# A change to a kernel

A Trainium2 kernel in Tile for eight cores. Each change is traced through the code before it is run; then its result is given, and at the end why.

## The inputs

From the reference program:

~~~python
D_MODEL = 1024
BATCH = 1
SEQ = 2048
DEPTH = 1
D_INNER = 2 * D_MODEL
GLA_WIDTH = D_INNER // 2
MLSTM_WIDTH = D_INNER - GLA_WIDTH
GLA_HEADS = 4
GLA_KEY_WIDTH = GLA_WIDTH // 2
GLA_DK = GLA_KEY_WIDTH // GLA_HEADS
GLA_DV = GLA_WIDTH // GLA_HEADS
GLA_GATE_RANK = 16
GLA_GATE_TAU = 16.0
MLSTM_HEADS = 4
MLSTM_DH = MLSTM_WIDTH // MLSTM_HEADS
QKV_BLOCK = 4
QKV_NBLOCKS = MLSTM_WIDTH // QKV_BLOCK
CONV_WIDTH = 4
CHUNK = 64
EPS = 1e-6
SPLIT_SIZES = (GLA_KEY_WIDTH, GLA_KEY_WIDTH, GLA_WIDTH, GLA_WIDTH, GLA_GATE_RANK, MLSTM_WIDTH, MLSTM_WIDTH)
PROJ_WIDTH = sum(SPLIT_SIZES)
kernel_name = "hymba_style_gla_mlstm_hybrid"
_first_inputs = setup_float32
_narrow_inputs = setup_float32
~~~

The reference program's inputs, by name, type and shape, before any split over the cores:

~~~text
x: bfloat16 [1, 2048, 1024]
norm_g: bfloat16 [1024]
w_in: bfloat16 [1024, 5136]
w_gla_gate_up: bfloat16 [16, 512]
b_gla_gate: bfloat16 [512]
gla_norm_g: bfloat16 [4, 256]
conv_w: bfloat16 [4, 1024]
conv_b: bfloat16 [1024]
w_q_m: bfloat16 [256, 4, 4]
w_k_m: bfloat16 [256, 4, 4]
w_v_m: bfloat16 [256, 4, 4]
w_igate: bfloat16 [3072, 4]
b_igate: bfloat16 [4]
w_fgate: bfloat16 [3072, 4]
b_fgate: bfloat16 [4]
mlstm_norm_g: bfloat16 [4, 256]
mlstm_skip: bfloat16 [1024]
w_out: bfloat16 [2048, 1024]
final_norm_g: bfloat16 [1024]
~~~

## The kernel

This version passes the check below. Parts that the changes do not touch are left out, as marked.

~~~python
import contextlib
import numpy as np
import concourse.bass as bass
import concourse.tile as tile
from concourse import mybir
from concourse.libnrt import (
    PhysicalAddress,
    get_dma_mask_from_physical,
    logical_to_physical_core_id,
)
BF = mybir.dt.bfloat16
F32 = mybir.dt.float32
I32 = mybir.dt.int32
ACT = mybir.ActivationFunctionType
OP = mybir.AluOpType
POOL = mybir.EngineType.Pool
GROUPS = [list(range(8))]
T = 1024
NT = 8
EPS = 1e-6
def input_shard_spec():
    return {}
# ... lines 23 to 43 left out
def kernel(tc: tile.TileContext, ins: dict, outs: list) -> None:
# ... lines 45 to 57 left out
    with st:
        P = st.enter_context(tc.sbuf_pool(name="persist", bufs=1))
        W = st.enter_context(tc.sbuf_pool(name="work", bufs=2))
        J = st.enter_context(tc.sbuf_pool(name="junkp", bufs=1))
# ... lines 62 to 65 left out
        PA = ps1.enter_context(tc.psum_pool(name="pa", bufs=4))
        PB = ps1.enter_context(tc.psum_pool(name="pb", bufs=4))
        def bank(dt=F32):
            return PA.tile([128, 512 if dt == F32 else 1024], dt, tag="bank", name="bank")
        def fill(dt=F32):
            return PB.tile([128, 512 if dt == F32 else 1024], dt, tag="fill", name="fill")
        grecv = P.tile([128, 8, 16], F32, name="grecv")
        recvS = P.tile([128, 770], BF, name="recvS")
        orecv = [P.tile([128, 2, 8, 64], BF, name=f"orecv{r}") for r in range(4)]
        xp = [X4.tile([128, 2, 1024], BF, tag="x4", name=f"x{i}") for i in range(2)]
        uT = P.tile([128, 8 * T], BF, name="uT")
        uv = uT[:].rearrange("p (n a k t) -> p n a k t", n=2, a=2, k=8)
        def u512(k, n):
            return uv[:, n, :, k, :]
        def u128(k, t):
            return uv[:, t // 4, (t // 2) % 2, k, (t % 2) * 128 : (t % 2 + 1) * 128]
        wbuf = P.tile([128, 8192], BF, name="wbuf")
        wouts = P.tile([128, 16, 1024], BF, name="wouts")
        own_u = [wouts[:, 4 + 2 * p : 6 + 2 * p, :].rearrange("p a (k t) -> p (a k) t", k=4) for p in range(2)]
        srcs4 = [wouts[:, 4 - 4 * z : 8 - 4 * z, :].rearrange("p r t -> p (r t)").rearrange("p (a k t) -> p a k t", a=2, k=8)
                 for z in range(2)]
        rem = [wouts[:, 2 * p : 2 * p + 2, :].rearrange("p a t -> p (a t)") for p in range(2)]
        yrecv = [wbuf[:].rearrange("p (r d) -> p r d", r=8), uT[:].rearrange("p (r d) -> p r d", r=8)]
        cc = st.enter_context(
            tc.collective(
                replica_groups=GROUPS,
                shared_outs=[grecv[:], recvS[:]] + [o[:] for o in orecv] + [wbuf[:], uT[:], wouts[:, 0:4, :]],
                sems=16,
            )
# ... lines 95 to 99 left out
        ident = P.tile([128, 256], F32, name="ident")
        s.dma_start(out=ident[:], in_=common_d[:, 0:256])
        vecb = P.tile([128, 25], BF, name="vecb")
        s.dma_start(out=vecb[:, 0:8], in_=ins["norm_g"][:].rearrange("(t p) -> p t", p=128))
        halo = T2.tile([3, 1024], BF, tag="t2", name="halo")
        s.dma_start(out=halo[:], in_=x[bass.ds(hf * 1021, 3), :])
        htab = P.tile([128, 9], F32, name="htab_s")
        s.dma_start(out=htab[:], in_=half_d[bass.ds(hf * 128, 128), :])
        def wload(wt, off, n):
            sy.dma_start(out=wt, in_=w_in[:, bass.ds(off, n)].rearrange("(k p) n -> p k n", p=128))
        wxm = P.tile([128, 8, 256], BF, name="wxm")
        wload(wxm[:], 3088 + h * 256, 256)
        ctab = P.tile([128, common_np.shape[1] - 256], F32, name="ctab_s")
# ... lines 113 to 116 left out
        bd4 = P.tile([128, 6, 4], BF, name="bd4")
# ... lines 118 to 124 left out
        wvr = wbuf[:, 0:2176].rearrange("p (k n) -> p k n", k=8)
        wk = wbuf[:, 2176:3200].rearrange("p (k n) -> p k n", k=8)
        wzg = wbuf[:, 3200:5248].rearrange("p (k n) -> p k n", k=8)
        wzm = wbuf[:, 5248:7296].rearrange("p (k n) -> p k n", k=8)
        v.memset(wbuf[:, 7296:8192], 0.0)
        wq = T2.tile([128, 8, 128], BF, tag="t2", name="wq")
        wload(wq[:], h * 128, 128)
        wg4 = P.tile([128, 2, 2, 3, 4], BF, name="wg4")
        for gi, nm in enumerate(("w_igate", "w_fgate")):
# ... lines 134 to 145 left out
        bg = P.tile([128, 2], BF, name="bg")
        for gi, nm in enumerate(("b_igate", "b_fgate")):
            sy.dma_start(out=bg[:, gi : gi + 1], in_=ins[nm][bass.ds(h, 1)].partition_broadcast(128))
        wup = P.tile([16, 128], BF, name="wup")
        sy.dma_start(out=wup[:], in_=ins["w_gla_gate_up"][:, bass.ds(h * 128, 128)])
        fg = P.tile([128, 1024], BF, name="fg")
        def load_late():
            wload(wvr[:, :, 256:272], 3072, 16)
            wload(wvr[:, :, 0:256], 1024 + h * 256, 256)
            wload(wk, 512 + h * 128, 128)
        def load_late2():
            for wt, off in ((wzg, 2048), (wzm, 4112)):
                g.dma_start(out=wt, in_=w_in[:, bass.ds(off + h * 256, 256)].rearrange("(k p) n -> p k n", p=128))
            g.dma_start(out=ctab[:], in_=common_d[:, 256:])
            g.dma_start(out=fg[:], in_=ins["final_norm_g"][:].partition_broadcast(128))
        def load_wouts():
            for q in range(4):
                sy.dma_start(out=wouts[:, q * 4 : q * 4 + 4, :],
                             in_=w_out[q * 512 : (q + 1) * 512, :].rearrange("(k p) n -> p k n", p=128))
        trif = ctab[:, 0:128]
# ... lines 166 to 172 left out
        idb = P.tile([128, 128], BF, name="idb")
        v.tensor_copy(out=idb[:], in_=idf)
        trii = trif.bitcast(I32)
        epsb = P.tile([128, 1], F32, name="epsb")
        v.memset(epsb[:], EPS)
        oneb = P.tile([128, 1], F32, name="oneb")
        v.memset(oneb[:], 1.0)
        zero1 = P.tile([128, 1], F32, name="zero1")
        v.memset(zero1[:], 0.0)
        lnq = P.tile([128, 1], F32, name="lnq")
        v.memset(lnq[:], -0.5 * float(np.log(128.0)))
        nhalf = P.tile([128, 4], F32, name="nhalf")
        v.memset(nhalf[:], -0.5)
        warm = P.tile([128, 1], F32, name="warm")
        s.activation(warm[:], oneb[:], ACT.Sqrt)
        vec = P.tile([128, 25], F32, name="vec")
        v.tensor_copy(out=vec[:, 0:8], in_=vecb[:, 0:8])
        ssq = P.tile([128, 9], F32, name="ssq")
        rstd = P.tile([128, 9], F32, name="rstd")
        hT = P.tile([128, 8, 3], BF, name="hT")
        def rms_stats(dst, src, n, t):
            junk = J.tile([128, 1024], BF, tag=f"junk{t % 2}", name="junk")
            if t % 2 == 0:
                s.activation(junk[0:n, :], src, ACT.Square, scale=1.0 / 32, accum_out=dst)
            else:
                v.scalar_tensor_tensor(out=junk[0:n, :], in0=src, scalar=1.0 / 1024, in1=src,
                                       op0=OP.mult, op1=OP.mult, accum_out=dst)
        def rsq(d):
            g.tensor_tensor(out=d, in0=d, in1=nhalf[0 : d.shape[0], 0 : d.shape[1]], op=OP.pow)
        def rstd_of(dst, src, n=128):
            s.activation(dst, src, ACT.Sqrt, bias=epsb[0:n, :])
            v.reciprocal(out=dst, in_=dst)
        def transposes(p):
            tw = [fill(BF), fill(BF)]
            for kk in range(2):
                for k2 in range(4):
                    for t in range(2):
                        pe.transpose(tw[kk][:, k2 * 256 + t * 128 : k2 * 256 + (t + 1) * 128],
                                     xp[p][:, t, (kk * 4 + k2) * 128 : (kk * 4 + k2 + 1) * 128], idb[:])
            return tw
        def tr_ev(p, tw):
            for k2 in range(4):
                for kk in range(2):
                    k = kk * 4 + k2
                    dst = own_u[p][:, k, :]
                    src = tw[kk][:, k2 * 256 : (k2 + 1) * 256]
                    if kk == 0:
                        s.activation(dst, src, ACT.Copy, scale=vec[:, k : k + 1])
                    else:
                        v.tensor_scalar(out=dst, in0=src, scalar1=vec[:, k : k + 1], scalar2=None, op0=OP.mult)
        own_f = [wouts[:, 4 + 2 * p : 6 + 2 * p, :].rearrange("p a t -> p (a t)") for p in range(2)]
        def share():
            for arm in tc.SwitchCoreId([POOL], n=512):
                rk = arm.logical % 8
                b0 = arm.logical - rk
                me, to = [logical_to_physical_core_id((b0 + i) % 128, arm.node_id_4, trn_type="TRN2") for i in (rk, rk ^ (4 if rk % 2 else 2))]
                pa = PhysicalAddress.from_phys(to)
                for p in range(2):
                    cc.remote_dma(rem[p], own_f[p], remote_sem=cc.sems[14 + p], pid=pa.pnc, routing_id=arm.pa.rid,
                                  dma_engine_mask=get_dma_mask_from_physical(me, to))
                for p in range(2):
                    cc.wait_inc(cc.sems[14 + p], bin(get_dma_mask_from_physical(to, me)).count("1"), acquire=[rem[p]])
        xmT = [P.tile([128, 3 + T], BF, name=f"xmT{t}") for t in range(2)]
        cT = P.tile([128, 2, T], BF, name="cT")
        def stats(p):
            for t in range(2):
                rms_stats(ssq[:, 2 * p + t : 2 * p + t + 1], xp[p][:, t, :], 128, t)
        def norm_x(p):
            rstd_of(rstd[:, 2 * p : 2 * p + 2], ssq[:, 2 * p : 2 * p + 2])
            for t in range(2):
                v.tensor_scalar(out=xp[p][:, t, :], in0=xp[p][:, t, :], scalar1=rstd[:, 2 * p + t : 2 * p + t + 1],
                                scalar2=None, op0=OP.mult)
        def xm_ev(t, off, bk):
            dst = xmT[t][:, bass.ds(off + 3, 512)]
            if t == 0:
                s.copy(dst, bk[:])
            else:
                v.tensor_copy(out=dst, in_=bk[:])
        man = tc.manual_schedule(engines={mybir.EngineType.PE, mybir.EngineType.Activation, mybir.EngineType.DVE, POOL})
        man.__enter__()
        hn = T2.tile([3, 1024], BF, tag="t2", name="hn")
        stats(0)
        norm_x(0)
        stats(1)
        def spin(n):
            bk = bank()
            for _ in range(n):
                pe.matmul(bk[:], wbuf[:, 7296:7424], wbuf[:, 7424:7936], start=True, stop=True)
        spin(11)
        t0 = transposes(0)
        spin(4)
        norm_x(1)
        tr_ev(0, t0)
        tr_ev(1, transposes(1))
        share()
        g.dma_start(out=uT[:, bass.ds(4096 - hl * 4096, 4096)], in_=wouts[:, 0:4, :].rearrange("p a t -> p (a t)"))
        v.memset(wbuf[:, 0:3200:152], 0.0)
        load_late()
        sy.dma_start(out=uT[:, bass.ds(hl * 4096, 4096)], in_=wouts[:, 4:8, :].rearrange("p a t -> p (a t)"))
        load_late2()
        def xm_mm(t, srcs):
            bk = bank()
            for a in range(2):
                for k in range(8):
                    pe.matmul(bk[:, a * 256 : (a + 1) * 256], wxm[:, k, t * 128 : (t + 1) * 128],
                              srcs[a][:, k * 256 : (k + 1) * 256], start=(k == 0), stop=(k == 7))
            return bk
        xl = [xm_mm(t, own_f) for t in range(2)]
        for t in range(2):
            xm_ev(t, hl * 512, xl[t])
        vg = P.tile([128, NT, 272], BF, name="vg")
        hoff = [hl * 512, 512 - hl * 512]
        toff = [hl * 4, 4 - hl * 4]
        def vr_step(z, t):
            vr_ev(z, t, vr_mm(z, t))
        def vr_mm(z, t):
            tw = fill()
            for k in range(8):
                pe.matmul(tw[:, 0:272], srcs4[z][:, t // 2, k, (t % 2) * 128 : (t % 2 + 1) * 128], wvr[:, k, :],
                          start=(k == 0), stop=(k == 7))
            return tw
        def vr_ev(z, t, tw, eng=None):
            dst = vg[:, bass.ds(toff[z] + t, 1), :]
            src = tw[:, 0:272].unsqueeze(1)
            if t % 2 == 0 or eng:
                s.copy(dst, src)
            else:
                v.tensor_copy(out=dst, in_=src)
        qraw = T2.tile([128, T], BF, tag="t2", name="qraw")
        ke = T2.tile([128, T], BF, tag="t2", name="ke")
        kg = P.tile([128, T], BF, name="kg")
        szT = P.tile([128, 4, T], BF, name="szT")
        items = [(wt, 0, "r", dst, z) for wt, dst in ((wq[:], qraw), (wk, kg)) for z in range(2)]
        for n in range(2):
            items += [(wzg if c < 2 else wzm, (c % 2) * 128, "z" if n == 0 or c < 2 else "s", szT[:, c, :], n)
                      for c in range(4)]
        state = {"i": 0, "k": 0, "bk": None, "pend": [], "fill": fill, "ev": 0}
        def ev_one():
            bk, kind, dst, n = state["pend"].pop(0)
            sl = bass.ds(hoff[n], 512) if kind == "r" else slice(n * 512, (n + 1) * 512)
            if kind == "r":
                state["ev"] += 1
                if state["ev"] % 2:
                    s.copy(dst[:, sl], bk[:])
                else:
                    v.tensor_copy(out=dst[:, sl], in_=bk[:])
            elif kind == "s":
                s.activation(dst[:, sl], bk[:], ACT.Silu)
            else:
                state["ev"] += 1
                if state["ev"] % 2:
                    s.copy(dst[:, sl], bk[:])
                else:
                    v.tensor_copy(out=dst[:, sl], in_=bk[:])
        def F(m):
            while m > 0 and state["i"] < len(items):
                wt, col, kind, dst, n = items[state["i"]]
                if state["k"] == 0:
                    state["bk"] = state["fill"]()
                k = state["k"]
                pe.matmul(state["bk"][:], wt[:, k, col : col + 128],
                          srcs4[n][:, :, k, :] if kind == "r" else u512(k, n),
                          start=(k == 0), stop=(k == 7))
                state["k"] += 1
                m -= 1
                if state["k"] == 8:
                    state["pend"].append((state["bk"], kind, dst, n))
                    state["k"] = 0
                    state["i"] += 1
        rms_stats(ssq[0:3, 8:9], halo[:], 3, 0)
        rstd_of(rstd[0:3, 8:9], ssq[0:3, 8:9], 3)
        v.tensor_scalar(out=hn[:], in0=halo[:], scalar1=rstd[0:3, 8:9], scalar2=flag[0:3, :],
                        op0=OP.mult, op1=OP.mult)
        s.activation(warm[:], oneb[:], ACT.Silu)
        F(8)
        ev_one()
        hb = fill(BF)
        for k in range(8):
            pe.transpose(hb[:, k * 4 : k * 4 + 3], hn[:, k * 128 : (k + 1) * 128], idb[0:3, 0:3])
        v.tensor_tensor(out=hT[:], in0=hb[:, 0:32].rearrange("p (k c) -> p k c", c=4)[:, :, 0:3],
                        in1=vec[:, 0:8].unsqueeze(2).to_broadcast([128, 8, 3]), op=OP.mult)
        v.tensor_copy(out=vec[:, 8:18], in_=vecb[:, 8:18])
        dg = P.tile([128, 2, 4, 128], BF, name="dg")
        for t in range(2):
            for k in range(4):
                v.tensor_scalar(out=dg[:, t, k, :], in0=idb[:], scalar1=vec[:, 8 + t * 4 + k : 9 + t * 4 + k],
                                scalar2=None, op0=OP.mult)
        bd = P.tile([128, 6, 128], BF, name="bd")
        for q in range(6):
            v.tensor_tensor(
                out=bd[:, q, :].rearrange("p (n e) -> p n e", e=4),
                in0=blkf.rearrange("p (n e) -> p n e", e=4),
                in1=bd4[:, q, :].unsqueeze(1).to_broadcast([128, 32, 4]), op=OP.mult)
        xr = {1: xm_mm(1, rem)}
        hps = fill()
# ... lines 368 to 376 left out
        def conv(n, t):
# ... lines 378 to 382 left out
            else:
                bk = F4.tile([128, 512], F32, tag="f4", name="cv")
# ... lines 385 to 395 left out
        bdt = T2.tile([128, 1024], BF, tag="t2", name="bdt")
        s.copy(bdt[:, 0:768], bdt_ps[:, 0:768])
        conv(1, 1)
        conv(0, 0)
        conv(1, 0)
        tw0 = vr_mm(0, 0)
        vr_ev(0, 0, tw0)
        conv(0, 1)
        s.activation(warm[:], oneb[:], ACT.Softplus)
        v.tensor_copy(out=vec[:, 18:25], in_=vecb[:, 18:25])
        nbg = P.tile([128, 1], F32, name="nbg")
        v.tensor_scalar(out=nbg[:], in0=vecb[:, 24:25], scalar1=-1.0, scalar2=None, op0=OP.mult)
        def bdq(q):
            return bdt[:, q * 128 : (q + 1) * 128]
        wg_ps = fill()
        for t in range(2):
            pe.matmul(wg_ps[:, t * 8 : t * 8 + 8], bdq(t), wg4[:, :, t, 0, :], start=True, stop=False)
            pe.matmul(wg_ps[:, t * 8 : t * 8 + 8], bdq(2 + t), wg4[:, :, t, 1, :], start=False, stop=True)
            pe.matmul(wg_ps[:, 16 + t * 8 : 24 + t * 8], bdq(4 + t), wg4[:, :, t, 2, :], start=True, stop=True)
        for t in range(2):
            pe.matmul(wg_ps[:, 128 + t * 128 : 256 + t * 128], bdq(2 + t), bdq(t), start=True, stop=True)
        wgc = P.tile([128, 32], BF, name="wgc")
        v.tensor_copy(out=wgc[:], in_=wg_ps[:, 0:32])
        kq = P.tile([128, 2, 128], BF, name="kq")
        v.tensor_scalar(out=kq[:].rearrange("p t c -> p (t c)"), in0=wg_ps[:, 128:384], scalar1=1.0 / 16,
                        scalar2=None, op0=OP.mult)
        vr_step(0, 1)
        gps = bank()
        for c in range(NT):
            gsl = gps[:, c * 8 : c * 8 + 8]
            for t in range(2):
                pe.matmul(gsl, cT[:, t, c * 128 : (c + 1) * 128], wgc[:, t * 8 : t * 8 + 8], start=(t == 0), stop=False)
            for t in range(2):
                pe.matmul(gsl, xmT[t][:, 3 + c * 128 : 3 + (c + 1) * 128], wgc[:, 16 + t * 8 : 24 + t * 8],
                          start=False, stop=(t == 1))
        gpart = P.tile([128, 4, 2, 8, 2], F32, name="gpart")
        for a in range(2):
            v.tensor_copy(out=gpart[:, :, a, :, :],
                          in_=gps[:, 0:64].rearrange("p (c q e) -> p e c q", c=8, q=2))
        inc = cc.remote_dma_broadcast_einops(
            grecv[:], gpart[:].rearrange("p e a c q -> p (e a c q)"), remote_sem=cc.sems[0],
            rearrange="R p (S q) -> S p R q", sizes={"q": 16})
        cc.wait_inc(cc.sems[0], inc, acquire=[grecv[:]])
        vm = P.tile([128, NT, 257], BF, name="vm")
        g.memset(vm[:, :, 256:257], 1.0)
        stg = J.tile([128, 8, 128], BF, tag="junk0", name="stg")
        g.memset(stg[:], 0.0)
        sc = X4.tile([128, 2, T], BF, tag="x4", name="sc")
        for c in range(2):
            g.tensor_scalar(out=sc[:, c, :], in0=cT[:, c, :], scalar1=vec[:, 18 + c : 19 + c], scalar2=None, op0=OP.mult)
        def vm_step(t2):
            bk = fill()
            for t in (0, 1):
                tt = t2 * 2 + t
                for c in range(2):
                    pe.matmul(bk[:, t * 256 + c * 128 : t * 256 + (c + 1) * 128],
                              xmT[c][:, 3 + tt * 128 : 3 + (tt + 1) * 128], bd[:, 4 + c, :], start=True, stop=True)
            s.copy(vm[:, t2 * 2 : t2 * 2 + 2, 0:256], bk[:].rearrange("p (t e) -> p t e", t=2))
        for t in range(4):
            vm_step(t)
        vr_step(0, 2)
        vr_step(0, 3)
        vr_step(1, 0)
        vr_step(1, 1)
        tw2 = vr_mm(1, 2)
        gsum = P.tile([128, 2, 8, 2], F32, name="gsum")
        v.tensor_reduce(out=gsum[:].rearrange("p a c q -> p (a c q)"),
                        in_=grecv[:].rearrange("p (e a) j -> p (a j) e", a=2),
                        axis=mybir.AxisListType.X, op=OP.add)
        ia = P.tile([128, 16], F32, name="ia")
        lm = P.tile([128, 16], F32, name="lm")
        gsv = gsum[:].rearrange("p a c q -> p (a c) q")
        v.tensor_scalar(out=lm[:], in0=gsv[:, :, 1], scalar1=bg[:, 1:2], scalar2=None, op0=OP.add)
        v.tensor_scalar(out=ia[:], in0=gsv[:, :, 0], scalar1=bg[:, 0:1], scalar2=None, op0=OP.add)
        s.activation(lm[:], lm[:], ACT.Softplus, scale=-1.0)
        vr_ev(1, 2, tw2)
        bps = bank()
        pe.matmul(bps[:, 0:16], trif, lm[:], start=True, stop=True)
        pe.matmul(bps[:, 16:32], onesf, lm[:], start=True, stop=True)
        vr_ev(1, 3, vr_mm(1, 3), True)
        tot = P.tile([128, 16], F32, name="tot")
        v.tensor_copy(out=tot[:], in_=bps[:, 16:32])
        inc_ = P.tile([128, 16], F32, name="inc_")
        v.tensor_tensor_scan(out=inc_[:], data0=tot[:], data1=zero1[:].to_broadcast([128, 16]), initial=0.0,
                             op0=OP.add, op1=OP.add)
        Bt = P.tile([128, 16], F32, name="Bt")
        v.tensor_tensor(out=inc_[:], in0=inc_[:], in1=tot[:], op=OP.subtract)
        v.tensor_tensor(out=Bt[:], in0=bps[:, 0:16], in1=inc_[:], op=OP.add)
        gt = P.tile([128, 16], F32, name="gt")
        v.tensor_tensor(out=gt[:], in0=ia[:], in1=Bt[:], op=OP.add)
        gtp = bank()
        pe.transpose(gtp[0:16, 0:128], gt[:], idf)
        rps = bank(BF)
        for t in range(NT):
            pe.transpose(rps[0:16, t * 128 : (t + 1) * 128], vg[:, t, 256:272], idb[:])
        F(4)
        cm = P.tile([16, 128], F32, name="cm")
        gT = P.tile([16, 128], F32, name="gT")
        v.tensor_copy(out=gT[:], in_=gtp[0:16, 0:128])
        v.tensor_tensor_scan(out=cm[:], data0=gT[:], data1=gT[:], initial=-1e30, op0=OP.max, op1=OP.max)
        dgm = P.tile([16, 16], F32, name="dgm")
        v.tensor_scalar(out=dgm[:], in0=idf[0:16, 0:16], scalar1=cm[:, 127:128], scalar2=None, op0=OP.mult)
        rT = T2.tile([16, T], BF, tag="t2", name="rT")
        v.tensor_copy(out=rT[:], in_=rps[0:16, :])
        cps = bank()
        pe.matmul(cps[0:16, 0:16], onesf[0:16, 0:16], dgm[:], start=True, stop=True)
        L = F4.tile([128, T], F32, tag="f4", name="L")
        Sp = F4.tile([128, T], F32, tag="f4", name="Sp")
        for n in range(2):
            sl = slice(n * 512, (n + 1) * 512)
            zp = bank()
            pe.matmul(zp[:], wup[:], rT[:, sl], start=True, stop=True)
            s.activation(L[:, sl], zp[:], ACT.Softplus, scale=-1.0, bias=nbg[:])
        s.activation(warm[:], oneb[:], ACT.Exp)
        F(8)
        state["ev"] = 2
        ev_one()
        def scan(n):
            sl = slice(n * 512, (n + 1) * 512)
            v.tensor_tensor_scan(out=Sp[:, sl], data0=L[:, sl], data1=zero1[:].to_broadcast([128, 512]),
                                 initial=0.0 if n == 0 else Sp[:, 511:512], op0=OP.add, op1=OP.add)
        off = P.tile([16, 16], F32, name="off")
        v.tensor_tensor(out=off[:], in0=cps[0:16, 0:16], in1=cmask, op=OP.add)
        om = P.tile([16, 1], F32, name="om")
        v.tensor_reduce(out=om[:], in_=off[:], axis=mybir.AxisListType.X, op=OP.max)
        Mx = P.tile([16, 128], F32, name="Mx")
        v.tensor_scalar(out=Mx[:], in0=cm[:], scalar1=om[:], scalar2=0.0, op0=OP.max, op1=OP.max)
        mtp = bank()
        pe.transpose(mtp[:, 0:16], Mx[:], idf[0:16, 0:16])
        pe.matmul(mtp[:, 16:17], sel7, Mx[:, 127:128], start=True, stop=True)
        mb = [bank(), bank()]
        for c in range(8):
            pe.matmul(mb[c // 4][:, (c % 4) * 128 : (c % 4 + 1) * 128],
                      htab[0:16, 1 + c : 2 + c].to_broadcast([16, 128]), Mx[:], start=True, stop=True)
        scan(0)
        scan(1)
        state["ev"] = 2
        nM = F4.tile([128, 8, 128], F32, tag="f4", name="nM")
        for n in range(2):
            s.copy(nM[:, n * 4 : n * 4 + 4, :].rearrange("p c t -> p (c t)"), mb[n][:])
        F(8)
        mt = P.tile([128, 16], F32, name="mt")
        v.tensor_tensor(out=mt[:], in0=mtp[:, 0:16], in1=Bt[:], op=OP.subtract)
        Mp = P.tile([128, 9], F32, name="Mp")
        v.tensor_scalar(out=Mp[:, 0:1], in0=mtp[:, 16:17], scalar1=flag, scalar2=None, op0=OP.mult)
        Sp3 = Sp[:].rearrange("p (c t) -> p c t", t=128)
        rf = P.tile([128, 9], F32, name="rf")
        v.tensor_copy(out=rf[:, 0:8], in_=Sp3[:, :, 63])
        v.tensor_copy(out=rf[:, 8:9], in_=Sp[:, T - 1 : T])
        eg2 = P.tile([128, 16], F32, name="eg2")
        v.tensor_tensor(out=eg2[:, 0:8], in0=rf[:, 0:8], in1=rf[:, 1:9], op=OP.subtract)
        v.tensor_scalar(out=eg2[:, 8:16], in0=rf[:, 0:8], scalar1=-1.0, scalar2=None, op0=OP.mult)
        df = F4.tile([128, T], F32, tag="f4", name="df")
        v.tensor_tensor(out=df[:].rearrange("p (c t) -> p c t", t=128), in0=Sp3,
                        in1=rf[:, 0:8].unsqueeze(2).to_broadcast([128, 8, 128]), op=OP.subtract)
        s.activation(ke[:], df[:], ACT.Exp, scale=1.0 / 16)
        s.activation(eg2[:], eg2[:], ACT.Exp, scale=1.0 / 16)
        state["ev"] = 2
        ev_one()
        F(4)
        eg = eg2[:, 0:8]
        injg = eg2[:, 8:16]
        v.tensor_copy(out=Mp[:, 1:9], in_=nM[:, :, 127])
        def own(name, src):
            d = P.tile([128, 8], F32, name=name + "d")
            o = P.tile([128, 8], F32, name=name)
            v.tensor_tensor(out=d[:], in0=src[:, 8:16], in1=src[:, 0:8], op=OP.subtract)
            v.scalar_tensor_tensor(out=o[:], in0=d[:], scalar=flag, in1=src[:, 0:8], op0=OP.mult, op1=OP.add)
            return o
        gow = own("gow", gt)
        mow = own("mow", mt)
        mex = P.tile([128, 3, 8], F32, name="mex")
        v.tensor_tensor(out=mex[:, 0, :], in0=gow[:], in1=Mp[:, 1:9], op=OP.subtract)
        v.tensor_tensor(out=mex[:, 1, :], in0=Mp[:, 0:8], in1=Mp[:, 1:9], op=OP.subtract)
        v.tensor_scalar(out=mex[:, 2, :], in0=mow[:], scalar1=-2.0,
                        scalar2=float(np.log(EPS)), op0=OP.mult, op1=OP.add)
        s.activation(mex[:], mex[:], ACT.Exp)
        wkx = mex[:, 0, :]
        dec = mex[:, 1, :]
        enm = mex[:, 2, :]
        wi = F4.tile([128, 8, 128], F32, tag="f4", name="wi")
        g.tensor_tensor(out=wi[:], in0=nM[:], in1=Mp[:, 0:8].unsqueeze(2).to_broadcast([128, 8, 128]), op=OP.subtract)
        state["ev"] = 2
        ev_one()
        v.memset(wouts[:, 0:16:4, 0:1], 0.0)
        load_wouts()
        v.tensor_tensor(out=kg[:], in0=kg[:], in1=ke[:], op=OP.mult)
        ktk = T2.tile([128, T], BF, tag="t2", name="ktk")
        E = F4.tile([128, 8, 128], F32, tag="f4", name="E")
        def e_step(e):
            v.scalar_tensor_tensor(out=E[:, e, :], in0=nM[:, e, :], scalar=gow[:, e : e + 1], in1=pbias,
                                   op0=OP.subtract, op1=OP.max)
        for e in range(4):
            e_step(e)
        kps = bank(BF)
        for c in range(8):
            pe.transpose(kps[:, c * 128 : (c + 1) * 128], kg[:, c * 128 : (c + 1) * 128], idb[:])
        s.copy(ktk[:], kps[:])
        Q = P.tile([128, 2, 256], F32, name="Q")
        Rb = P.tile([128, 8, 256], BF, name="Rb")
        sendS = P.tile([128, 770], BF, name="sendS")
        C = P.tile([128, 2, 2, 257], F32, name="C")
        Cb = P.tile([128, 8, 2, 257], BF, name="Cb")
        def km_step(c):
            bk = bank()
            for d in range(2):
                pe.matmul(bk[:, d * 128 : (d + 1) * 128], cT[:, d, c * 128 : (c + 1) * 128], kq[:, d, :],
                          start=True, stop=True)
            km = W.tile([128, 256], BF, tag="km", name="km")
            s.activation(km[:], bk[:, 0:256], ACT.Copy, scale=wkx[:, c : c + 1])
            return km
        def gla_state(c):
            bk = bank()
            pe.matmul(bk[:, 0:256], ktk[:, c * 128 : (c + 1) * 128], vg[:, c, 0:256], start=True, stop=True)
            if c == 0:
                v.tensor_copy(out=Q[:, 0, :], in_=bk[:, 0:256])
            else:
                v.scalar_tensor_tensor(out=Q[:, c % 2, :], in0=Q[:, (c - 1) % 2, :], scalar=eg[:, c - 1 : c],
                                       in1=bk[:, 0:256], op0=OP.mult, op1=OP.add)
            s.activation(Rb[:, c + 1, :] if c < 7 else sendS[:, 0:256], Q[:, c % 2, :], ACT.Copy,
                         scale=eg[:, c : c + 1])
        def ml_state(c, km):
            for d in range(2):
                bk = bank()
                pe.matmul(bk[:, 0:257], km[:, d * 128 : (d + 1) * 128], vm[:, c, :], start=True, stop=True)
                nx = (c + 1) % 2
                if c == 0:
                    v.tensor_copy(out=C[:, nx, d, :], in_=bk[:, 0:257])
                else:
                    dst = C[:, nx, d, :] if c < 7 else sendS[:, 256 + d * 257 : 256 + (d + 1) * 257]
                    v.scalar_tensor_tensor(out=dst, in0=C[:, c % 2, d, :], scalar=dec[:, c : c + 1],
                                           in1=bk[:, 0:257], op0=OP.mult, op1=OP.add)
                if c < 7:
                    if d == 0:
                        g.tensor_copy(out=Cb[:, c + 1, d, :], in_=C[:, nx, d, :])
                    else:
                        s.copy(Cb[:, c + 1, d, :], C[:, nx, d, :])
        kmT = X4.tile([128, 2, T], BF, tag="x4", name="kmT")
        def kmT_step(j):
            d, n = j // 2, j % 2
            tw = bank()
            pe.matmul(tw[:], kq[:, d, :], cT[:, d, n * 512 : (n + 1) * 512], start=True, stop=True)
            dst = kmT[:, d, n * 512 : (n + 1) * 512]
            if j % 2:
                v.tensor_copy(out=dst, in_=tw[:])
            else:
                s.copy(dst, tw[:])
        qe = T2.tile([128, T], BF, tag="t2", name="qe")
        wib = T2.tile([128, T], BF, tag="t2", name="wib")
        wib2 = T2.tile([128, T], BF, tag="t2", name="wib2")
        qgi = T2.tile([128, T], BF, tag="t2", name="qgi")
        Eb = J.tile([128, 8, 128], BF, tag="junk1", name="Eb")
        qg = P.tile([128, T], BF, name="qg")
        qw = X4.tile([128, 2, T], BF, tag="x4", name="qw")
        qwi = X4.tile([128, 2, T], BF, tag="x4", name="qwi")
        def loop_extra(c):
            if c == 0:
                s.activation(wib[:], wi[:].rearrange("p c t -> p (c t)"), ACT.Exp, scale=-1.0)
            elif c == 2:
                s.activation(wib2[:], nM[:].rearrange("p c t -> p (c t)"), ACT.Exp, scale=-1.0, bias=Mp[:, 0:1])
            elif c == 4:
                s.activation(qe[:], df[:], ACT.Exp, scale=-1.0 / 16, bias=lnq[:])
            if c in (1, 2):
                g.tensor_tensor(out=qw[:, c - 1, :], in0=cT[:, c - 1, :], in1=wib[:], op=OP.mult)
            if c in (4, 5):
                g.tensor_tensor(out=qwi[:, c - 4, :], in0=cT[:, c - 4, :], in1=wib2[:], op=OP.mult)
            if c in (0, 2, 4, 6):
                e_step(4 + c // 2)
            if c == 5:
                v.tensor_tensor(out=qg[:], in0=qraw[:], in1=qe[:], op=OP.mult)
        def qgi_step(q):
            v.tensor_scalar(out=qgi[:, q * 128 : (q + 1) * 128], in0=qg[:, q * 128 : (q + 1) * 128],
                            scalar1=injg[:, q : q + 1], scalar2=None, op0=OP.mult)
        kms = km_step(0)
        F(4)
        for c in range(8):
            gla_state(c)
            nkm = km_step(c + 1) if c < 7 else None
            F(2)
            ml_state(c, kms)
            kms = nkm
            if len(state["pend"]) > 1 or c % 2 == 1:
                if state["pend"]:
                    ev_one()
            F(2)
            loop_extra(c)
        rs = cc.sems[1]
        for arm in tc.SwitchCoreId([POOL], n=512):
            ph = logical_to_physical_core_id((arm.logical ^ 1) % 128, arm.node_id_4, trn_type="TRN2")
            pa = PhysicalAddress.from_phys(ph)
            cc.remote_dma(recvS[:], sendS[:], remote_sem=rs, pid=pa.pnc, routing_id=arm.pa.rid,
                          dma_engine_mask=0xFFFF)
        cc.wait_inc(rs, 16, acquire=[recvS[:]])
        for j in range(4):
            kmT_step(j)
        F((8 - state["k"]) % 8)
        s.activation(Eb[:], E[:], ACT.Exp, scale=-1.0)
        while state["pend"]:
            state["ev"] = 1
            ev_one()
        def silu_z(c, n):
            sl = slice(n * 512, (n + 1) * 512)
            s.activation(szT[:, c : c + 2, sl], szT[:, c : c + 2, sl], ACT.Silu)
        xres = P.tile([128, 2, 1024], BF, name="xres")
        for r in range(2):
            for a in range(2):
                sy.dma_start(out=xres[a * 64 : (a + 1) * 64, r, :],
                             in_=x[bass.ds(pid * 64 + (a * 1024 + r * 512), 64), :])
        ini = P.tile([128, 770], BF, name="ini")
        ps1.close()
        PT = st.enter_context(tc.psum_pool(name="pt", bufs=1))
        PZ = st.enter_context(tc.psum_pool(name="pz", bufs=1))
        PO = st.enter_context(tc.psum_pool(name="po", bufs=4))
        PC = st.enter_context(tc.psum_pool(name="pc", bufs=2))
        oT = [T2.tile([128, 2, 512], BF, tag="t2", name=f"oT{r}") for r in range(4)]
        def fill2():
            return PC.tile([128, 512], F32, tag="acc", name="accf")
        yout = [None, None]
        state["fill"] = fill2
        def cs(c):
            return slice(c * 128, (c + 1) * 128)
        def spair():
            return PZ.tile([128, 2, 128], F32, tag="sp", name="sp")
        def gla_a(pr):
            c0 = pr * 2
            sp = spair()
            for i in range(2):
                pe.matmul(sp[:, i, :], kg[:, cs(c0 + i)], qg[:, cs(c0 + i)], start=True, stop=True)
            v.copy_predicated(out=stg[:, c0 : c0 + 2, :], mask=trii.unsqueeze(1).to_broadcast([128, 2, 128]),
                              data=sp[:])
            return None
        def gla_b(pr, sm):
            c0 = pr * 2
            og = PO.tile([128, 512], F32, tag="o", name="og")
            for i in range(2):
                o_ = og[:, i * 256 : (i + 1) * 256]
                pe.matmul(o_, stg[:, c0 + i, :], vg[:, c0 + i, 0:256], start=True, stop=False)
                if c0 + i:
                    pe.matmul(o_, qg[:, cs(c0 + i)], Rb[:, c0 + i, :], start=False, stop=False)
                pe.matmul(o_, qgi[:, cs(c0 + i)], ini[:, 0:256], start=False, stop=True)
            return [og[:, 0:256], og[:, 256:512]]
        def gla_q(pr, views):
            ss = W.tile([128, 2], F32, tag="ssg", name="ssg")
            for i in range(2):
                j1 = W.tile([128, 256], BF, tag="j1", name="j1")
                s.activation(j1[:], views[i], ACT.Square, scale=1.0 / 16, accum_out=ss[:, i : i + 1])
            return ss, None
        def gla_r(pr, ss, dn):
            v.tensor_scalar(out=ss[:], in0=ss[:], scalar1=EPS, scalar2=None, op0=OP.add)
            rsq(ss[:])
        def on_step(views, ss):
            on = W.tile([128, 2, 256], BF, tag="on", name="on")
            for i in range(2):
                s.activation(on[:, i, :], views[i][:, 0:256], ACT.Copy, scale=ss[:, i : i + 1])
            return on
        def tr_step(on):
            tp = PT.tile([128, 512], BF, tag="tp", name="tp")
            for e in range(2):
                for i in range(2):
                    pe.transpose(tp[:, (e * 2 + i) * 128 : (e * 2 + i + 1) * 128], on[:, i, e * 128 : (e + 1) * 128], idb[:])
            return tp
        def gla_c(pr, tp):
            c0 = pr * 2
            r, o2 = pr // 2, (pr % 2) * 256
            for e in range(2):
                v.scalar_tensor_tensor(out=oT[r][:, e, o2 : o2 + 256], in0=tp[:, e * 256 : (e + 1) * 256],
                                       scalar=vec[:, 22 + e : 23 + e], in1=szT[:, e, c0 * 128 : c0 * 128 + 256],
                                       op0=OP.mult, op1=OP.mult)
            if pr % 2 == 1:
                exchange(r)
        def ml_a(pr):
            c0 = pr * 2
            sp = spair()
            for i in range(2):
                for d in range(2):
                    pe.matmul(sp[:, i, :], kmT[:, d, cs(c0 + i)], cT[:, d, cs(c0 + i)], start=(d == 0), stop=(d == 1))
            sm = W.tile([128, 2, 128], BF, tag="sm", name="sm")
            v.tensor_tensor(out=sm[:], in0=sp[:], in1=Eb[:, c0 : c0 + 2, :], op=OP.mult)
            return sm
        def ml_b(pr, sm):
            c0 = pr * 2
            views = []
            for i in range(2):
                c = c0 + i
                omm = PO.tile([128, 512], F32, tag="o", name="om")
                pe.matmul(omm[:, 0:257], sm[:, i, :], vm[:, c, :], start=True, stop=False)
                for d in range(2):
                    if c:
# ... lines 784 to 789 left out
        def ml_q(pr, views):
            ss = W.tile([128, 2], F32, tag="ssm", name="ssm")
            dn = W.tile([128, 2], F32, tag="dn", name="dn")
            for i in range(2):
                s.activation(dn[:, i : i + 1], views[i][:, 256:257], ACT.Square, scale=float(EPS ** 0.5))
                j1 = W.tile([128, 256], BF, tag="j1", name="j1")
                s.activation(j1[:], views[i][:, 0:256], ACT.Square, scale=1.0 / 16, accum_out=ss[:, i : i + 1])
            return ss, dn
        def ml_r(pr, ss, dn):
            c0 = pr * 2
            for i in range(2):
                v.scalar_tensor_tensor(out=ss[:, i : i + 1], in0=dn[:, i : i + 1], scalar=enm[:, c0 + i : c0 + i + 1],
                                       in1=ss[:, i : i + 1], op0=OP.max, op1=OP.add)
            rsq(ss[:])
        def ml_c(pr, tp):
            c0 = pr * 2
            r, o2 = pr // 2, (pr % 2) * 256
            tmp = W.tile([128, 2, 256], BF, tag="tmp", name="tmp")
            tsl = slice(c0 * 128, c0 * 128 + 256)
            for e in range(2):
                v.scalar_tensor_tensor(out=tmp[:, e, :], in0=tp[:, e * 256 : (e + 1) * 256],
                                       scalar=vec[:, 20 + e : 21 + e], in1=sc[:, e, tsl], op0=OP.mult, op1=OP.add)
            v.tensor_tensor(out=oT[2 + r][:, :, o2 : o2 + 256], in0=tmp[:], in1=szT[:, 2:4, tsl], op=OP.mult)
            if pr % 2 == 1:
                exchange(2 + r)
        def exchange(q):
            rs = cc.sems[2 + q]
            inc = cc.remote_dma_broadcast_einops(
                orecv[q][:], oT[q][:], remote_sem=rs, rearrange="R p c (S t) -> S p c R t", sizes={"t": 64})
            cc.wait_inc(rs, inc, acquire=[orecv[q][:]])
        def part(acc, q, n, start, stop):
            for hh in range(4):
                for c in range(2):
                    row = (q // 2) * 8 + hh * 2 + c
                    pe.matmul(acc[:], orecv[q][:, c, 2 * hh : 2 * hh + 2, :].rearrange("p a t -> p (a t)"),
                              wouts[:, row, n * 512 : (n + 1) * 512],
                              start=(start and hh == 0 and c == 0), stop=(stop and hh == 3 and c == 1))
        accs, yf, ysv = {}, [None, None], [None, None]
        def outg(r, n, late=False):
            if late:
                accs[r, n] = PO.tile([128, 512], F32, tag="o", name="acco")
            else:
                accs[r, n] = PC.tile([128, 512], F32, tag="acc", name="acc")
            part(accs[r, n], r, n, True, False)
            pe.matmul(accs[r, n][:], idb[:], xres[:, r, n * 512 : (n + 1) * 512], start=False, stop=False)
        def outm(r, n):
            if n == 0:
                yf[r] = F4.tile([128, 1024], F32, tag="f4", name=f"yf{r}")
                ysv[r] = P.tile([128, 4], F32, name=f"ys{r}")
            sl = slice(n * 512, (n + 1) * 512)
            acc = accs[r, n]
            part(acc, 2 + r, n, False, True)
            jj = W.tile([128, 512], BF, tag="jj", name="jj")
            s.activation(jj[:], acc[:], ACT.Square, scale=1.0 / 32, accum_out=ysv[r][:, n : n + 1])
            v.tensor_tensor(out=yf[r][:, sl], in0=acc[:], in1=fg[:, sl], op=OP.mult)
        glist = [(q, n) for q in (0, 2) for n in range(2)]
        gst = {"i": 0, "k": 0}
        def G(m):
            while m > 0 and gst["i"] < 4:
                q, n = glist[gst["i"]]
                if (0, n) not in accs:
                    accs[0, n] = PC.tile([128, 512], F32, tag="acc", name="acc")
                hh, c = gst["k"] // 2, gst["k"] % 2
                row = (q // 2) * 8 + gst["k"]
                pe.matmul(accs[0, n][:], orecv[q][:, c, 2 * hh : 2 * hh + 2, :].rearrange("p a t -> p (a t)"),
                          wouts[:, row, n * 512 : (n + 1) * 512],
                          start=(q == 0 and gst["k"] == 0), stop=(q == 2 and gst["k"] == 7))
                gst["k"] += 1
# ... lines 858 to 861 left out
        def outy0(n):
            sl = slice(n * 512, (n + 1) * 512)
            if n == 0:
                yf[0] = F4.tile([128, 1024], F32, tag="f4", name="yf0")
                ysv[0] = P.tile([128, 4], F32, name="ys0")
                accs["y"] = F4.tile([128, 1024], F32, tag="f4", name="y0")
            y = accs["y"]
            v.tensor_tensor(out=y[:, sl], in0=accs[0, n][:], in1=xres[:, 0, sl], op=OP.add)
            jj = W.tile([128, 512], BF, tag="jj", name="jj")
            s.activation(jj[:], y[:, sl], ACT.Square, scale=1.0 / 32, accum_out=ysv[0][:, n : n + 1])
            g.tensor_tensor(out=yf[0][:, sl], in0=y[:, sl], in1=fg[:, sl], op=OP.mult)
        def outn(r):
            ys = ysv[r]
            yo = T2.tile([128, 1024], BF, tag="t2", name=f"yout{r}")
            v.scalar_tensor_tensor(out=ys[:, 2:3], in0=ys[:, 0:1], scalar=EPS, in1=ys[:, 1:2], op0=OP.add, op1=OP.add)
            g.tensor_tensor(out=ys[:, 3:4], in0=ys[:, 2:3], in1=nhalf[:, 0:1], op=OP.pow)
            s.activation(yo[:, 0:512], yf[r][:, 0:512], ACT.Copy, scale=ys[:, 3:4])
            v.tensor_scalar(out=yo[:, 512:1024], in0=yf[r][:, 512:1024], scalar1=ys[:, 3:4], scalar2=None, op0=OP.mult)
            yout[r] = yo
# ... lines 881 to 896 left out
        def own_rows(r):
            for a in range(2):
                row = a * 1024 + r * 512
                sy.dma_start(out=out[row : row + 64, :], in_=yout[r][a * 64 : (a + 1) * 64, :])
        def store_q(r, q):
            row = (q // 2) * 1024 + r * 512
            sy.dma_start(
                out=out[row + 64 : row + 512, :].rearrange("(c b t) d -> b t c d", b=2, t=32)[q % 2],
                in_=yrecv[r][q * 32 : (q + 1) * 32, 1:8, :])
        units = [("g", 0), ("g", 1), ("m", 0), ("m", 1), ("g", 2), ("g", 3), ("m", 2), ("m", 3)]
        sms, vs, qs = {}, {}, {}
        NU = 8
        def A(u):
            k, p = units[u]
            sms[u] = gla_a(p) if k == "g" else ml_a(p)
        def B(u):
            k, p = units[u]
            vs[u] = (gla_b if k == "g" else ml_b)(p, sms[u])
            qs[u] = (gla_q if k == "g" else ml_q)(p, vs[u])
        def Rr(u):
            k, p = units[u]
            (gla_r if k == "g" else ml_r)(p, *qs[u])
# ... lines 919 to 928 left out
        for u in range(NU):
# ... lines 930 to 936 left out
            if u == 0:
                ev_one()
            F((4, 4, 4, 4, 0, 0, 0, 0)[u])
            G((0, 0, 0, 0, 6, 7, 3, 3)[u])
# ... lines 941 to 945 left out
            if u in (1, 3):
                ev_one()
            if u == 3:
                silu_z(0, 1)
# ... lines 950 to 954 left out
        gather(0, 4)
        outg(1, 0, True)
        outg(1, 1, True)
        outm(1, 0)
        outm(1, 1)
        outn(1)
        gather(1, 4)
        with tc.manual_schedule(engines={mybir.EngineType.SP}):
            own_rows(0)
            sync = P.tile([1, 2], BF, name="sync")
# ... lines 965 to 972 left out
~~~

## The check

Each version is built for the chip and then run in the instruction-level simulator with its race detector on. The run must end, and the outputs must be finite and agree with the reference within bounds. A version can fail by a data race, a semaphore race, a deadlock, NaN or inf, wrong values, a read of memory that it has not written, or a refusal by the build. The simulator fills memory that was never written with NaN and refuses most reads of bytes that still belong to an earlier tile. Tile gives a tile its slot at its first write; tiles of one tag take their slots in the order in which the code first writes them, while other ready work may be reordered; a deadlock over slots is found when the kernel is built.

## Change 1, to the kernel above

~~~diff
--- before.py
+++ after.py
@@ -302,7 +302,7 @@
         ke = T2.tile([128, T], BF, tag="t2", name="ke")
         kg = P.tile([128, T], BF, name="kg")
         szT = P.tile([128, 4, T], BF, name="szT")
-        items = [(wt, 0, "r", dst, z) for wt, dst in ((wq[:], qraw), (wk, kg)) for z in range(2)]
+        items = [(wt, 0, "r", dst, z) for wt, dst, z in ((wq[:], qraw, 0), (wk, kg, 0), (wk, kg, 1), (wq[:], qraw, 1))]
         for n in range(2):
             items += [(wzg if c < 2 else wzm, (c % 2) * 128, "z" if n == 0 or c < 2 else "s", szT[:, c, :], n)
                       for c in range(4)]
@@ -456,7 +456,7 @@
         vr_step(0, 2)
         vr_step(0, 3)
         vr_step(1, 0)
-        vr_step(1, 1)
+        vr_ev(1, 1, vr_mm(1, 1), True)
         tw2 = vr_mm(1, 2)
         gsum = P.tile([128, 2, 8, 2], F32, name="gsum")
         v.tensor_reduce(out=gsum[:].rearrange("p a c q -> p (a c q)"),
@@ -485,10 +485,10 @@
         v.tensor_tensor(out=gt[:], in0=ia[:], in1=Bt[:], op=OP.add)
         gtp = bank()
         pe.transpose(gtp[0:16, 0:128], gt[:], idf)
+        F(4)
         rps = bank(BF)
         for t in range(NT):
             pe.transpose(rps[0:16, t * 128 : (t + 1) * 128], vg[:, t, 256:272], idb[:])
-        F(4)
         cm = P.tile([16, 128], F32, name="cm")
         gT = P.tile([16, 128], F32, name="gT")
         v.tensor_copy(out=gT[:], in_=gtp[0:16, 0:128])
@@ -496,7 +496,7 @@
         dgm = P.tile([16, 16], F32, name="dgm")
         v.tensor_scalar(out=dgm[:], in0=idf[0:16, 0:16], scalar1=cm[:, 127:128], scalar2=None, op0=OP.mult)
         rT = T2.tile([16, T], BF, tag="t2", name="rT")
-        v.tensor_copy(out=rT[:], in_=rps[0:16, :])
+        s.copy(rT[:], rps[0:16, :])
         cps = bank()
         pe.matmul(cps[0:16, 0:16], onesf[0:16, 0:16], dgm[:], start=True, stop=True)
         L = F4.tile([128, T], F32, tag="f4", name="L")
@@ -507,9 +507,6 @@
             pe.matmul(zp[:], wup[:], rT[:, sl], start=True, stop=True)
             s.activation(L[:, sl], zp[:], ACT.Softplus, scale=-1.0, bias=nbg[:])
         s.activation(warm[:], oneb[:], ACT.Exp)
-        F(8)
-        state["ev"] = 2
-        ev_one()
         def scan(n):
             sl = slice(n * 512, (n + 1) * 512)
             v.tensor_tensor_scan(out=Sp[:, sl], data0=L[:, sl], data1=zero1[:].to_broadcast([128, 512]),
@@ -531,9 +528,11 @@
         scan(1)
         state["ev"] = 2
         nM = F4.tile([128, 8, 128], F32, tag="f4", name="nM")
+        F(12)
         for n in range(2):
             s.copy(nM[:, n * 4 : n * 4 + 4, :].rearrange("p c t -> p (c t)"), mb[n][:])
-        F(8)
+        state["ev"] = 2
+        ev_one()
         mt = P.tile([128, 16], F32, name="mt")
         v.tensor_tensor(out=mt[:], in0=mtp[:, 0:16], in1=Bt[:], op=OP.subtract)
         Mp = P.tile([128, 9], F32, name="Mp")
@@ -550,9 +549,6 @@
                         in1=rf[:, 0:8].unsqueeze(2).to_broadcast([128, 8, 128]), op=OP.subtract)
         s.activation(ke[:], df[:], ACT.Exp, scale=1.0 / 16)
         s.activation(eg2[:], eg2[:], ACT.Exp, scale=1.0 / 16)
-        state["ev"] = 2
-        ev_one()
-        F(4)
         eg = eg2[:, 0:8]
         injg = eg2[:, 8:16]
         v.tensor_copy(out=Mp[:, 1:9], in_=nM[:, :, 127])
@@ -577,8 +573,6 @@
         g.tensor_tensor(out=wi[:], in0=nM[:], in1=Mp[:, 0:8].unsqueeze(2).to_broadcast([128, 8, 128]), op=OP.subtract)
         state["ev"] = 2
         ev_one()
-        v.memset(wouts[:, 0:16:4, 0:1], 0.0)
-        load_wouts()
         v.tensor_tensor(out=kg[:], in0=kg[:], in1=ke[:], op=OP.mult)
         ktk = T2.tile([128, T], BF, tag="t2", name="ktk")
         E = F4.tile([128, 8, 128], F32, tag="f4", name="E")
@@ -655,6 +649,9 @@
                 s.activation(wib2[:], nM[:].rearrange("p c t -> p (c t)"), ACT.Exp, scale=-1.0, bias=Mp[:, 0:1])
             elif c == 4:
                 s.activation(qe[:], df[:], ACT.Exp, scale=-1.0 / 16, bias=lnq[:])
+            if c == 2:
+                v.memset(wouts[:, 0:16:4, 0:1], 0.0)
+                load_wouts()
             if c in (1, 2):
                 g.tensor_tensor(out=qw[:, c - 1, :], in0=cT[:, c - 1, :], in1=wib[:], op=OP.mult)
             if c in (4, 5):
@@ -686,13 +683,12 @@
             cc.remote_dma(recvS[:], sendS[:], remote_sem=rs, pid=pa.pnc, routing_id=arm.pa.rid,
                           dma_engine_mask=0xFFFF)
         cc.wait_inc(rs, 16, acquire=[recvS[:]])
+        F(12)
+        while state["pend"]:
+            ev_one()
         for j in range(4):
             kmT_step(j)
-        F((8 - state["k"]) % 8)
         s.activation(Eb[:], E[:], ACT.Exp, scale=-1.0)
-        while state["pend"]:
-            state["ev"] = 1
-            ev_one()
         def silu_z(c, n):
             sl = slice(n * 512, (n + 1) * 512)
             s.activation(szT[:, c : c + 2, sl], szT[:, c : c + 2, sl], ACT.Silu)
~~~

### Trace

1. The hunks, in order.
- `items`: the first four entries become (wq,z0), (wk,z0), (wk,z1), (wq,z1). They touch `qraw` (tag t2), `kg`, `wq` (t2) and `srcs4` (views of `wouts`).
- `vr_step(1, 1)` becomes `vr_ev(..., True)`: the copy goes to ScalarE.
- `F(4)` moves ahead of the `rps` transposes.
- `rT` is copied from `rps` by `s.copy`.
- `F(8)`, `state["ev"] = 2` and `ev_one()` after the Exp warm-up are removed.
- `F(12)` comes before the `nM` copies. `F(8)` after them becomes `ev = 2; ev_one()`.
- `ev_one(); F(4)` after the `ke`/`eg2` Exps is removed.
- The `wouts` memset and `load_wouts()` leave their place before the `kg` multiply.
- They reappear in `loop_extra(2)`.
- After the `recvS` wait come `F(12)` and a drain of `pend`, before `kmT_step`. The old partial `F` and drain are removed.

2. Count of F before the loop. The printed calls of the old text give F(8)=8, F(4)=12, F(8)=20, F(8)=28, F(4)=32, so items 0 to 3 are complete before `load_wouts()`. Four `ev_one()` calls pop 0, 1, 2 and 3. These counts close without any unseen F. In the new text: F(8)=8, with item 0 evicted to `qraw`; F(4)=12, so item 1 is half done; F(12)=24, which completes items 1 and 2, with pend=[1,2]. The `ev_one()` after the `nM` copies pops item 1 into `kg` at `hoff[0]`. The `ev_one()` after `wi` pops item 2 into `kg` at `hoff[1]`. `hoff` is `[hl*512, 512-hl*512]`, so the two halves cover `kg`. Does `v.tensor_tensor(out=kg[:], in0=kg[:], in1=ke[:])` read an unwritten half? No: both evictions stand above it, which is exactly what the reordering of the items serves.

3. The loop. `F(4)` after `km_step(0)` gives 28.
- c=0: F(2)=30, pend is empty, F(2)=32. Item 3 is complete, pend=[3].
- c=1: F(2)=34 opens item 4; the odd c calls `ev_one()`, which pops item 3 into the second half of `qraw`; F(2)=36.
- c=2: 38, 40, pend=[4], then the memset and `load_wouts()`.
- c=3: pops 4; count 44.
- c=5: pops 5; count 52.
- c=7: pops 6; count 60, item 7 half done.

The read `v.tensor_tensor(out=qg[:], in0=qraw[:], ...)` is at c=5, after the pop at c=1. No half of `qraw` is unwritten.

4. Can `load_wouts()` overwrite source data of item 3? Item 3 reads `srcs4[1]`, that is `wouts` rows 0 to 3, and its last matmul is traced at c=0. The memset of `wouts[:, 0:16:4, 0:1]` and the four loads are traced at c=2. They therefore carry write-after-read edges on item 3, on item 1 (rows 4 to 7) and on the `vr_mm` reads. From item 4 on, the kind is "z" or "s" and the moving operand is `u512(k, n)` in `uT`. The received rows 0 to 3 were acquired by `wait_inc` in `share()`, far above. The first reader of the new contents is `part` or `G`, in the tail. Each of the four loads still overlaps one memset element (rows 0, 4, 8, 12), so the ordering device moves whole.

5. Count after the loop. F(12) takes 60 to 72: items 7 and 8 complete, k=0, pend=[7,8], both drained. The old text had 32+4+32=68, k=4, and `F((8-4)%8)`=F(4) gave 72 as well. The tail thus starts from the same i=9, k=0 and empty pend, and the partly unseen F and `ev_one` lines of the unit loop meet the same items. `ps1.close()` is reached with no open PB tile in either version.

6. PSUM tag "fill", four slots. Item 1's tile is opened at the moved `F(4)`; `vr_mm(1, 3)` has its eviction above. At F(12) two tiles are live. In the loop there is at most one pending and one being filled. After the loop, 7 and 8 are live. Each eviction stands above any demand for a fifth slot, so no cycle forms in program order.

7. PSUM tag "bank", four slots. The order gtp, rps, cps, zp, zp, mtp, mb0, mb1 is unchanged. The release of `rps` moves from VectorE to ScalarE. Does the `mtp` allocation wait on something behind it? `s.copy(rT[:], rps[0:16, :])` stands above the `zp` Softplus and above `mtp`. The PE instructions of F(12) wait on no release of `mb`; the `nM` copies follow. This is acyclic. `kps` comes after `nM` has drained `mb`.

8. Tag t2, whose buffer count is in a left-out line. The life of `wq` grows: its last read was item 1, at the removed F(8); now it is item 3 at c=0. Does that need one slot more? First writes run halo, wq, hn, qraw, bdt, rT, ke, ktk, wib, wib2, qe. Live at `rT`: wq, qraw, rT. At `ke`: wq, qraw, ke. At `ktk`, after the `kg` multiply: wq, qraw, ktk. `wib` is written in `loop_extra(0)`, after the F(2) that ends item 3, so `wq` is gone by then. In program order the untouched code already has four live at c=2 (qraw, ktk, wib, wib2), because `qw` reads `wib` after `wib2` is written. The longer life peaks at three and raises no maximum. If slots went round in rotation instead, `qe` (11th) must not land on `qraw` (4th), as both are read at c=5; the old text would then need at least eight, and with eight `wib2` takes the slot of `wq`, free since c=0. Either way it closes.

9. Engine legality. ScalarE reads bf16 from PSUM in `s.copy(rT[:], rps...)`; ScalarE may read PSUM at any dtype. The parity of `state["ev"]`: before the loop 3, so item 3 goes to 4, which is `v.tensor_copy` into `qraw[:, bass.ds(hoff[1], 512)]`. VectorE already writes dynamic slices built from `hl`, in `xm_ev` and in `vr_ev` with `toff[1]`. Items 4 to 8 alternate: s, v, s, v, s. In the tail the parity is off from the old (9 against 2), so the same item may change engine; values are equal and both queues keep program order.

10. `vr_ev(1, 1, ..., True)` writes the same slice of `vg` on ScalarE. The reads, `rps` transposes, `gla_state` and `gla_b`, come later in the text. The moved `F(4)` reads `wk` (now item 1) from `wbuf`, loaded in `load_late()` on SP long before, behind the VectorE memset; nothing in that load waits on PE work traced later.

11. Other engines. The SP loads at c=2 wait for the VectorE memset, which waits for PE at c=0; neither waits for a later SP instruction. The `xres` loads have no tie to them. No semaphore, increment or `wait_inc` is changed. Remote writes into `wbuf` and `uT` belong to `gather`, partly left out; reads of both regions by F reach the same point (72) before the tail, so that relation does not move.

12. PE accumulation: item 1 is half summed while `rps`, `cps` and `zp` matmuls run. Its tile owns its bank, so no `start=True` elsewhere clears its bits.

13. Weighing. No fault was met. The riskiest access is the late second half of `qraw` together with the reload of `wouts`. It closes on F(2) at c=0 ending item 3, `ev_one()` at c=1, and `if c == 2:` ahead of the memset. What stays open is the unseen t2 count and the builder's treatment of it, covered in step 8. The forecast is a pass.

Verdict before the run: it passes the check (chance of passing: 90 in 100).

### Result

The version passed the check.

## Why change 1 passed

A near version deadlocked:

~~~text
concourse.bass_interp.DeadlockException: Deadlock detected!
Core 0, ins I-3578, BassTilePoolBoundary (release boundary of pool pb) from kernel.py::701 deadlocked waiting for instruction I-3660, InstTensorCopy from kernel.py::324 to complete in instruction I-3578
Core 0, ins I-3586, BassTilePoolBoundary (alloc boundary of pool po) from kernel.py::704 deadlocked waiting for instruction I-3578, BassTilePoolBoundary (release boundary of pool pb) from kernel.py::701 to complete in instruction I-3586
[cut]
~~~

From that version to this one:

~~~diff
--- before.py
+++ after.py
@@ -684,5 +684,5 @@
                           dma_engine_mask=0xFFFF)
         cc.wait_inc(rs, 16, acquire=[recvS[:]])
-        F(8)
+        F(12)
         while state["pend"]:
             ev_one()
~~~

The easiest place to break is `ps1.close()`. It releases `PB`, where `fill` tiles live, and the tail pools `PT`, `PZ`, `PO` and `PC` follow.

Each item takes eight matmuls. The calls before the loop give 8 + 4 + 12 = 24, `F(4)` gives 28, and eight trips of 4 give 60. `F(12)` reaches 72 = 9 × 8, so items 7 and 8 are complete. `while state["pend"]` evicts both, and no open tile of `PB` crosses the close.

In the near version `F(8)` stops at 68. Item 7 is evicted, but item 8 has four of its eight matmuls and is not in `pend`. Its other matmuls and its copy are traced after the close. The message fits: the release boundary of pool pb (I-3578) waits for the later InstTensorCopy I-3660, and the alloc boundary of pool po (I-3586) waits for I-3578. By the parity of `ev`, item 8 is the ninth count, odd, hence the `s.copy` in the last branch of `ev_one`. The link from the copy back to a boundary is cut. Likely it runs through ScalarE's order, where item 8's copy is queued behind work in the new pools.

The rule comes from the message: a pool's release waits for every access to its tiles, later-traced ones included.

On a chip. No chip run of this version is shown, and a pass in the simulator leaves that open.

The trace in hindsight. The forecast was right. Step 5 decided it: 60 + 12 = 72, k = 0, empty `pend`, and "`ps1.close()` is reached with no open PB tile". The near run confirms that this count matters.

Recounting found 24 before the loop, 32 at c=0, 40 at c=2, 60 after it, and `ev` at 9.

Step 13 ranked `qraw` and the `wouts` reload as riskiest. Both close as stated, but the near run broke at the pool boundary, which step 13 does not mention.

Step 8 rested on the left-out t2 buffer count. The pass settles that t2 has room in this version. It also settles the doubt about unseen tail calls in step 5 for the checker.

To carry over. When a change moves or resizes calls of a stepwise matmul filler, total the steps up to the point where its PSUM pool is closed. Check that the total is a multiple of one item's steps and that every finished item is evicted before the close.
